# A change to a kernel

A Trainium2 kernel in Tile for eight cores. Each change is traced through the code before it is run; then its result is given, and at the end why.

## The inputs

From the reference program:

~~~python
D_MODEL = 1024
BATCH = 1
SEQ = 1024
DEPTH = 1
GDN_HEADS = 8
GDN_DK = 128
GDN_DV = 128
CONV_K = 4
CHUNK = 64
DSA_HEADS = 8
DSA_DH = 128
KV_RANK = 256
IDX_HEADS = 8
IDX_DIM = 64
TOPK_MAX = 256
Q_BLOCK = 128
NUM_BUCKETS = 32
MAX_DISTANCE = 128
EPS = 1e-6
GDN_W = GDN_HEADS * GDN_DV
DSA_W = DSA_HEADS * DSA_DH
SPLITS = (GDN_HEADS * GDN_DK, GDN_HEADS * GDN_DK, GDN_W,
          GDN_W, GDN_HEADS, GDN_HEADS,
          DSA_W, KV_RANK, DSA_W,
          IDX_HEADS * IDX_DIM, IDX_DIM, IDX_HEADS,
          2 * D_MODEL)
PROJ_W = sum(SPLITS)
kernel_name = 'hybrid_gdn_dsa_gated_merge_block'
_drawn_inputs = setup_float32
def setup_float32(seed: int = 0) -> dict:
    key = jax.random.key(0)
    ks = jax.random.split(key, 20)
    nrm = jax.random.normal
    D = D_MODEL
    x = nrm(ks[0], (BATCH, SEQ, D), jnp.float32)
    c = nrm(ks[1], (BATCH, D), jnp.float32)
    norm_g = 1.0 + 0.02 * nrm(ks[2], (DEPTH, D), jnp.float32)
    w_ada = nrm(ks[3], (DEPTH, D, 3 * D), jnp.float32) * D ** -0.5
    b_ada = 0.01 * nrm(ks[4], (DEPTH, 3 * D), jnp.float32)
    w_in = nrm(ks[5], (DEPTH, D, PROJ_W), jnp.float32) * D ** -0.5
    conv_w = nrm(ks[6], (DEPTH, CONV_K, 2 * GDN_HEADS * GDN_DK + GDN_W), jnp.float32) * CONV_K ** -0.5
    a_log = jnp.log(jax.random.uniform(ks[7], (DEPTH, GDN_HEADS), jnp.float32, 1.0, 16.0))
    dt = jnp.exp(jax.random.uniform(ks[8], (DEPTH, GDN_HEADS), jnp.float32,
                                    math.log(1e-3), math.log(1e-1)))
    dt_bias = jnp.log(jnp.expm1(dt))
    gdn_norm_g = 1.0 + 0.02 * nrm(ks[9], (DEPTH, GDN_DV), jnp.float32)
    w_o_gdn = nrm(ks[10], (DEPTH, GDN_W, D), jnp.float32) * GDN_W ** -0.5
    kv_norm_g = 1.0 + 0.02 * nrm(ks[11], (DEPTH, KV_RANK), jnp.float32)
    w_uk = nrm(ks[12], (DEPTH, KV_RANK, DSA_HEADS, DSA_DH), jnp.float32) * KV_RANK ** -0.5
    w_uv = nrm(ks[13], (DEPTH, KV_RANK, DSA_HEADS, DSA_DH), jnp.float32) * KV_RANK ** -0.5
    w_o_dsa = nrm(ks[14], (DEPTH, DSA_W, D), jnp.float32) * DSA_W ** -0.5
    w_out = nrm(ks[15], (DEPTH, D, D), jnp.float32) * D ** -0.5
    rel_bias = 0.5 * nrm(ks[16], (NUM_BUCKETS, DSA_HEADS), jnp.float32)
    final_g = 1.0 + 0.02 * nrm(ks[17], (D,), jnp.float32)
    return {'x': x, 'c': c, 'norm_g': norm_g, 'w_ada': w_ada, 'b_ada': b_ada, 'w_in': w_in,
            'conv_w': conv_w, 'a_log': a_log, 'dt_bias': dt_bias, 'gdn_norm_g': gdn_norm_g,
            'w_o_gdn': w_o_gdn, 'kv_norm_g': kv_norm_g, 'w_uk': w_uk, 'w_uv': w_uv,
            'w_o_dsa': w_o_dsa, 'w_out': w_out, 'rel_bias': rel_bias, 'final_g': final_g}
def setup_float32(seed=0):
    import zlib
    import numpy as np
    out = dict(_drawn_inputs(seed))
    spreads = {}
    factors = {'norm_g': 5.61,
     'b_ada': 6.559,
     'gdn_norm_g': 28.98,
     'kv_norm_g': 8.0,
     'rel_bias': 3.61,
     'final_g': 7.96}
    for name, (base, spread) in spreads.items():
        noise = np.random.default_rng([zlib.crc32(name.encode()), seed]).standard_normal(out[name].shape)
        drawn = base * np.exp(spread * noise) if base else spread * noise
        out[name] = __import__('jax').numpy.asarray(drawn.astype(out[name].dtype))
    for name, factor in factors.items():
        out[name] = (out[name] * factor).astype(out[name].dtype)
    return out
def setup_inputs():
    return {k: jnp.asarray(v).astype(jnp.bfloat16) for k, v in setup_float32(0).items()}
~~~

## The kernel

This version passes the check below. Parts that the changes do not touch are left out, as marked.

~~~python
import math
import numpy as np
import concourse.bass as bass
from concourse import mybir
from concourse.libnrt import PhysicalAddress, get_dma_mask_from_physical, logical_to_physical_core_id
dt = mybir.dt
F32, BF, HF = dt.float32, dt.bfloat16, dt.float16
ALU = mybir.AluOpType
ACTF = mybir.ActivationFunctionType
AX = mybir.AxisListType
GROUPS = [list(range(8))]
NEG = -1.0e30
EPS = 1e-6
N_BISECT = 12
NP = 4
QMAX = 16384.0
def input_shard_spec():
    eight = ("core_a", "core_b", "hbm")
    return {
        "w_ada": (None, None, eight),
        "b_ada": (None, eight),
        "a_log": (None, eight),
        "dt_bias": (None, eight),
    }
def _bucket(n):
    n = max(n, 0)
    if n < 16:
        return n
    v = 16 + int(np.float32(np.log(np.float32(n) / np.float32(16.0))) / np.float32(math.log(8.0)) * np.float32(16))
    return min(v, 31)
# ... lines 31 to 57 left out
def kernel(tc, ins, outs):
# ... lines 59 to 71 left out
    with es:
# ... lines 73 to 79 left out
        QO, UO, CO = 30720, 38912, 45088
        def mm(tag="d"):
            return ps.tile([128, 512], F32, name="mm" + tag, tag=tag)
        def mmh(tag="d"):
            return ps.tile([128, 1024], HF, name="mmh" + tag, tag=tag)
        def half():
            return psw.tile([128, 512], F32, name="w", tag="w")
# ... lines 87 to 89 left out
        wrm = const.tile([128, 1], F32, name="wrm")
        nc.vector.memset(wrm[:], 0.0)
        nc.scalar.activation(wrm[:], wrm[:], ACTF.Silu)
        vec = const.tile([8, 128], BF, name="vec")
        dma(out=vec[:], in_=ins["c"].rearrange("o (k p) -> (o k) p", p=128))
        c32 = const.tile([128, 256], F32, name="c32")
# ... lines 96 to 98 left out
        wada = wp.tile([128, 8, 384], BF, name="wada", offset=0)
        wav = ins["w_ada"][0].rearrange("(k p) n -> p k n", p=128)
        dma(out=wada[:, 0:4], in_=wav[:, 0:4])
        xo = act.tile([128, 1024], BF, name="xo")
        dma(out=xo[:], in_=x.rearrange("(l r) d -> l r d", r=8)[:, bass.ds(pid, 1), :].rearrange("l r d -> l (r d)"))
        dma(out=wada[:, 4:8], in_=wav[:, 4:8])
        vec1 = const.tile([14, 128], BF, name="vec1")
# ... lines 106 to 114 left out
        wkv = wp.tile([128, 8, 272], BF, name="wkv", offset=6144)
        dma(out=wkv[:, :, 0:256], in_=wink[:, :, 5136:5392])
        wg = wp.tile([128, 8, 8, 128], BF, name="wg", offset=20992)
        wgv = w_in[:, 0:4096].rearrange("(k p) (g h n) -> p k g h n", p=128, g=4, h=8)
        dma(out=wg[:, :, 1], in_=wgv[:, :, 1, bass.ds(pid, 1), :].rearrange("p k h n -> p k (h n)"))
        wki = wp.tile([128, 8, 2, 64], BF, name="wki", offset=10752)
        gate0.append(dma(out=wki[:, :, 0], in_=wink[:, :, 6928:6992]))
        gate0.append(dma(out=wkv[:, :, 256:272], in_=wink[:, :, 4096:4112]))
        alog = const.tile([128, 2], BF, name="alog")
        adma(out=alog[:, 0:1], in_=ins["a_log"][:, :].broadcast_to([128, 1]))
        adma(out=alog[:, 1:2], in_=ins["dt_bias"][:, :].broadcast_to([128, 1]))
        tpos = const.tile([128, 1], F32, name="tpos")
        dma(out=tpos[:], in_=tpos_d[:, bass.ds(pid, 1)])
        sel = const.tile([16, 2], HF, name="sel")
        dma(out=sel[:], in_=sel_d[bass.ds(pid, 1), :, :].rearrange("o p n -> (o p) n"))
        vec2 = const.tile([12, 128], BF, name="vec2")
# ... lines 131 to 134 left out
        rb = const.tile([128, 2, 8], BF, name="rb")
# ... lines 136 to 138 left out
        oh = const.tile([128, 376], HF, name="oh")
        gate0.append(dma(out=oh[:], in_=oh_d[bass.ds(pid, 1), :, :].rearrange("o p n -> (o p) n")))
        gateh.append(dma(out=wg[:, :, 0], in_=wgv[:, :, 0, bass.ds(pid, 1), :].rearrange("p k h n -> p k (h n)")))
        wqi = wp.tile([128, 8, 512], BF, name="wqi", offset=12800)
        gate3.append(dma(out=wqi[:], in_=wink[:, :, 6416:6928]))
        wwi = wp.tile([128, 8, 8], BF, name="wwi")
# ... lines 145 to 147 left out
        e48 = const.tile([80, 16], HF, name="e48")
        gate3.append(dma(out=e48[:], in_=e48_d[:, :]))
        lv = const.tile([128, 7, 128], HF, name="lv")
# ... lines 151 to 153 left out
        wuk = wp.tile([128, 2, 128], BF, name="wuk", offset=57856)
# ... lines 155 to 160 left out
        wuv = wp.tile([128, 2, 8, 128], BF, name="wuv", offset=53760)
        late.append(dma(out=wuv[:], in_=ins["w_uv"][0].rearrange("(t p) h d -> p t h d", p=128)))
        gate4 = []
        def wsq(n, o):
            v = ins[n][0].rearrange("(k p) n -> p k n", p=128)
            t = wp.tile([128, 8, 1024], BF, name=n, offset=o)
            for j in range(4):
                late.append(dma(out=t[:, 2 * j:2 * j + 2], in_=v[:, 2 * j:2 * j + 2]))
            return t
        wod = wsq("w_o_dsa", 0)
        wog = wsq("w_o_gdn", 37376)
        fg = const.tile([128, 1024], BF, name="fg")
# ... lines 173 to 176 left out
        def gate(dmas, on):
            for d in dmas:
                tc.add_manual_dep(d.ins, on.ins.name, mybir.DependencyInfo(mybir.DependencyClass.Sync, mybir.DependencyReason.DATA), reason="hold for the exchange")
        mhalf = const.tile([128, 16], F32, name="mhalf")
        nc.gpsimd.memset(mhalf[:], -0.5)
        identh = const.tile([128, 128], HF, name="identh")
        nc.vector.tensor_copy(identh[:], ident)
        identb = const.tile([128, 128], BF, name="identb")
        nc.vector.tensor_copy(identb[:], ident)
        negm = const.tile([128, 128], BF, name="negm")
        nc.vector.tensor_scalar(negm[:], tri, -1.0, -NEG, ALU.add, ALU.mult)
        ones32 = const.tile([128, 128], F32, name="ones32")
        nc.gpsimd.memset(ones32[:], 1.0)
        ones1 = const.tile([128, 1], BF, name="ones1")
        nc.gpsimd.memset(ones1[:], 1.0)
        io8 = const.tile([128, 8], F32, name="io8")
        nc.gpsimd.iota(io8[:], pattern=[[1, 8]], base=0, channel_multiplier=0, allow_small_or_imprecise_dtypes=True)
        esel = const.tile([128, 8, 8, 16], BF, name="esel")
        nc.gpsimd.tensor_copy(esel[:], identb[:].rearrange("p (b q) -> p b q", q=16).unsqueeze(2).broadcast_to([128, 8, 8, 16]))
        cols = const.tile([128, 34], F32, name="cols")
        pv = mmh()
        nc.tensor.transpose(pv[:, 0:8].bitcast(BF), vec[:], identb[0:8, 0:8])
        nc.vector.tensor_copy(cols[:, 0:8], pv[:, 0:8].bitcast(BF))
        sc = const.tile([128, 8], HF, name="sc")
        nc.scalar.activation(sc[:], cols[:, 0:8], ACTF.Silu)
        pv1 = mmh()
        nc.tensor.transpose(pv1[:, 0:14].bitcast(BF), vec1[:], identb[0:14, 0:14])
        nc.vector.tensor_copy(cols[:, 8:22], pv1[:, 0:14].bitcast(BF))
        def gather(dst, src, pat="R p f -> S p R f", rearr=False, stream=None, ns=None):
            with tc.collective(replica_groups=GROUPS, shared_outs=[dst], sems=1, stream=stream) as cc:
                (r,) = cc.sems
                kw = {"rearrange": pat} if rearr else {"repeat": pat}
                inc = cc.remote_dma_broadcast_einops(dst, src, remote_sem=r, **kw)
                cc.wait_inc(r, inc, acquire=[dst], expected_ns=ns)
        def rstd(out, ss, n, scale, eps):
            t = wk.tile([128, n], F32, name="rst%d" % n, tag="rst")
            nc.vector.tensor_scalar(t[:], ss, scale, eps, ALU.mult, ALU.add)
            nc.gpsimd.tensor_tensor(out, t[:], mhalf[:, 0:n], ALU.pow)
        junk = ar.tile([128, 1024], BF, name="junk", offset=QO)
        ssx = act.tile([128, 2], F32, name="ssx")
# ... lines 217 to 219 left out
        rx = act.tile([128, 1], F32, name="rx")
        rstd(rx[:], ssx[:, 0:1], 1, 1.0 / 1024, EPS)
        xr = wk.tile([128, 1024], HF, name="xr", tag="f4", bufs=2)
        for kk in range(2):
            nc.vector.tensor_scalar(xr[:, 512 * kk:512 * kk + 512], xo[:, 512 * kk:512 * kk + 512], rx[:], None, ALU.mult)
        xT = ar.tile([128, 1024], HF, name="xT", offset=QO + 2048)
        px = mmh("g")
        for k in range(8):
            nc.tensor.transpose(px[:, 128 * k:128 * k + 128], xr[:, 128 * k:128 * k + 128], identh[:])
        nc.vector.tensor_copy(xT[:, 0:512], px[:, 0:512])
        lx = nc.scalar.copy(xT[:, 512:1024], px[:, 512:1024])
        gate(gateh, lx)
        hTa = ar.tile([128, 8, 1024], HF, name="hTa", offset=0)
# ... lines 233 to 237 left out
        mod_own = const.tile([128, 3], F32, name="mod_own")
        mo = nc.vector.tensor_add(mod_own[:], pm[:, 0:3], cols[:, 16:19])
        gate(gate0, mo)
        mod = const.tile([128, 8, 3], F32, name="mod")
        gather(mod[:], mod_own[:], ns=1200)
        modf = mod[:].rearrange("p r j -> p (r j)")
        gg = const.tile([128, 8], F32, name="gg")
        nc.vector.scalar_tensor_tensor(gg[:], modf[:, 8:16], 1.0, cols[:, 8:16], ALU.add, ALU.mult)
        alf = act.tile([128, 2], F32, name="alf")
        nc.gpsimd.tensor_copy(alf[:], alog[:])
        ea = act.tile([128, 1], F32, name="ea")
        nc.scalar.activation(ea[:], alf[:, 0:1], ACTF.Exp)
        nc.scalar.activation(wrm[:], ea[:], ACTF.Silu)
        hT = act.tile([128, 8, 128], HF, name="hT")
# ... lines 252 to 258 left out
        gsm = const.tile([128, 8], HF, name="gsm")
        nc.gpsimd.tensor_scalar(gsm[:], modf[:, 16:24], 0.25, 0.0, ALU.mult, ALU.add)
        gd = nc.dram_tensor("gate_row", (1024,), HF)
        dma(out=gd.rearrange("(k p) -> p k", p=128), in_=gsm[:])
        gr = act.tile([128, 1024], HF, name="gr")
        late.append(dma(out=gr[:], in_=gd.rearrange("(o n) -> o n", o=1).broadcast_to([128, 1024])))
        nc.gpsimd.tensor_copy(wki[:, :, 1], wki[:, :, 0])
        kvo = act.tile([128, 512], HF, name="kvo")
# ... lines 267 to 271 left out
        for k in range(8):
            nc.tensor.matmul(pk[:, 0:128], wki[:, k].rearrange("p a b -> p (a b)"), hT[:, k], start=(k == 0), stop=(k == 7))
        nc.scalar.copy(kvo[:, 256:384], pk[:, 0:128])
        for k in range(8):
            nc.tensor.matmul(pk[0:16, 128:256], wkv[:, k, 256:272], hT[:, k], start=(k == 0), stop=(k == 7))
        nc.vector.tensor_copy(kvo[0:16, 384:512], pk[0:16, 128:256])
        ssc = act.tile([128, 1], F32, name="ssc")
        nc.scalar.activation(junk[:, 0:256], pc[:, 0:256], ACTF.Square, accum_out=ssc[:])
        rc = act.tile([128, 1], F32, name="rc")
        rstd(rc[:], ssc[:], 1, 1.0 / 256, EPS)
        ckn = act.tile([128, 256], F32, name="ckn")
# ... lines 283 to 289 left out
        kva = ar.tile([128, 8, 512], HF, name="kva", offset=16384)
        gather(kva[:], kvo[:], stream="kv", ns=4500)
        kvn = kva[:].rearrange("p r (s b q) -> p s b r q", s=4, b=8)
        ckN = act.tile([128, 2, 8, 128], HF, name="ckN")
        for t in range(2):
            nc.gpsimd.tensor_copy(ckN[:, t].rearrange("p b (r q) -> p b r q", r=8), kvn[:, t])
        kiN = act.tile([128, 8, 128], HF, name="kiN")
        nc.scalar.copy(kiN[:].rearrange("p b (r q) -> p b r q", r=8), kvn[:, 2])
        abN = act.tile([16, 8, 128], HF, name="abN")
        gate(gate2, nc.vector.tensor_copy(abN[:].rearrange("p b (q r) -> p b q r", r=8), kva[0:16, :, 384:512].rearrange("p r (b q) -> p b q r", b=8)))
# ... lines 300 to 304 left out
        with tc.issue_after(last.ins):
            for kt in (1, 2, 4, 6, 7):
                v = hTa[:, :, 128 * kt:128 * kt + 128]
                lhv = nc.vector.tensor_scalar(v, v, gg[:, kt:kt + 1], modf[:, kt:kt + 1], ALU.mult, ALU.add)
        pv2 = mmh()
        nc.tensor.transpose(pv2[:, 0:12].bitcast(BF), vec2[:], identb[0:12, 0:12])
        nc.vector.tensor_copy(cols[:, 22:34], pv2[:, 0:12].bitcast(BF))
        dg = ar.tile([128, 12, 128], HF, name="dg", offset=CO + 4224)
        with tc.issue_after(lhp.ins):
          for i in range(12):
            nc.gpsimd.tensor_scalar(dg[:, i], identh[:], cols[:, 22 + i:23 + i], 0.0, ALU.mult, ALU.add)
        up = ar.tile([128, 3, 1028], HF, name="up", offset=UO)
        nc.gpsimd.memset(up[:, :, 0:4], 0.0)
        qkv = ar.tile([128, 4, 1024], HF, name="qkv", offset=QO)
        lastm = [None]
        def proj(g, hf, tag="d"):
            p = mm(tag)
            for i, k in enumerate((1, 2, 0, 5, 4, 6, 7, 3)):
                m = nc.tensor.matmul(p[:].rearrange("p (r n) -> p r n", r=4), wg[:, k, g], hTa[:, 4 * hf:4 * hf + 4, 128 * k:128 * k + 128], start=(i == 0), stop=(i == 7))
            lastm[0] = m
            return p
        with tc.issue_after(lkv.ins):
            for g in (1, 0):
                upv = up[:, g, 4:1028].rearrange("p (b q r) -> p r b q", b=8, r=8)
                for hf in range(2):
# ... lines 330 to 332 left out
                    else:
                        nc.scalar.copy(upv[:, 4:8], p[:].rearrange("p (r b q) -> p r b q", r=4, b=8))
        lastq = lastm[0]
        pab = mm()
# ... lines 337 to 339 left out
        zz = act.tile([128, 2, 8], F32, name="zz")
        nc.vector.tensor_scalar(zz[:, 0], pabv[:, 0], alf[:, 1:2], None, ALU.add)
        nc.vector.tensor_scalar(zz[:, 1], pabv[:, 1], -1.0, None, ALU.mult)
        za = act.tile([128, 2, 8], F32, name="za")
        nc.vector.scalar_tensor_tensor(za[:], zz[:], -1.0, zz[:], ALU.mult, ALU.max)
        ltanh = nc.scalar.activation(za[:], za[:], ACTF.Tanh, scale=0.5)
        sq = ar.tile([128, 2, 1024], BF, name="sq", offset=CO + 8192)
# ... lines 347 to 357 left out
        with tc.issue_after(lastq.ins):
            qiT = act.tile([128, 4, 128], HF, name="qiT")
# ... lines 360 to 362 left out
            wis = act.tile([128, 8], F32, name="wis")
            nc.vector.tensor_copy(wis[:], pwi[:, 0:8])
            wab = act.tile([128, 8], F32, name="wab")
            nc.vector.tensor_scalar(wab[:], wis[:], -1.0, None, ALU.mult)
            nc.vector.tensor_max(wab[:], wab[:], wis[:])
            wsg = act.tile([128, 8], F32, name="wsg")
            nc.vector.tensor_scalar(wsg[:], wis[:], 0.0, None, ALU.is_ge)
            nc.vector.tensor_scalar(wsg[:], wsg[:], -2.0, 1.0, ALU.mult, ALU.add)
            dsg = act.tile([128, 8, 128], HF, name="dsg")
            for h in range(8):
                nc.vector.tensor_scalar(dsg[:, h], identh[:], wsg[:, h:h + 1], 0.0, ALU.mult, ALU.add)
            pq = mm()
            for m in range(4):
# ... lines 376 to 378 left out
            kidx = wk.tile([128, 1024], F32, name="kidx", tag="f4", bufs=2)
            nc.gpsimd.iota(kidx[:].rearrange("p (b r q) -> p b r q", b=8, r=8), pattern=[[128, 8], [1, 8], [8, 16]], base=0, channel_multiplier=0, allow_small_or_imprecise_dtypes=True)
            cmask = const.tile([128, 1024], BF, name="cmask")
        with tc.issue_after(lhv.ins):
            nc.vector.tensor_scalar(cmask[:], kidx[:], tpos[:], -NEG, ALU.is_gt, ALU.mult)
        with tc.issue_after(lhv.ins):
            rbd = const.tile([128, 8], HF, name="rbd")
            nc.vector.tensor_sub(rbd[:], rb[:, 0], rb[:, 1])
            rsel = ar.tile([128, 4 * 132], HF, name="rsel", offset=CO)
            nc.gpsimd.memset(rsel[:], 0.0)
            for g in range(4):
                gs = slice(32 * g, 32 * g + 32)
                nc.vector.tensor_copy(
                    rsel[gs].rearrange("p (m x) -> p m x", x=132)[:, :, 0:128].rearrange("p m (h y) -> p m h y", y=16)[:, :, :, g],
                    rbd[gs].unsqueeze(1).broadcast_to([32, 4, 8]))
        epst = const.tile([128, 1], F32, name="epst")
        nc.gpsimd.memset(epst[:], EPS)
        halft = const.tile([128, 1], F32, name="halft")
        nc.gpsimd.memset(halft[:], 0.5)
        gp = nc.gpsimd
        ex = ar.tile([80, 16, 128], BF, name="ex", offset=20480)
        gp.tensor_copy(ex[:], e48[:].unsqueeze(2).broadcast_to([80, 16, 128]))
        with tc.issue_after(lsil.ins):
            nc.scalar.activation(za[:], za[:], ACTF.Ln, scale=0.5, bias=halft[:])
            lss = act.tile([128, 16], F32, name="lss")
            nc.scalar.activation(lss[:], pss[:, 0:16], ACTF.Ln, bias=epst[:])
        with tc.issue_after(lsil.ins):
            sp = act.tile([128, 2, 8], F32, name="sp")
            nc.vector.scalar_tensor_tensor(sp[:], zz[:], 0.0, za[:], ALU.max, ALU.subtract)
            pdc = pss[:, 32:48]
            nc.tensor.matmul(pdc[:, 0:8], tri, sp[:, 0], start=True, stop=True)
            nc.tensor.matmul(pdc[:, 8:16], ones32[:], sp[:, 0], start=True, stop=True)
            dd = act.tile([128, 2, 8], F32, name="dd")
            nc.vector.tensor_scalar(dd[:].rearrange("p a b -> p (a b)"), pdc[:, 0:16], ea[:], -1.0, ALU.mult, ALU.mult)
            l5 = act.tile([128, 5, 16], BF, name="l5")
            e16 = act.tile([128, 16], F32, name="e16")
            lr = act.tile([128, 16], F32, name="lr")
            gp.tensor_tensor(e16[:, 0:8], dd[:, 0], sp[:, 1], ALU.subtract)
            gp.tensor_scalar(e16[:, 8:16], dd[:, 0], 1.0, -0.5 * math.log(128.0), ALU.mult, ALU.add)
            gp.tensor_copy(l5[:, 0], e16[:])
            gp.tensor_tensor(lr[:], e16[:], l5[:, 0], ALU.subtract)
            gp.tensor_copy(l5[:, 1], lr[:])
            gp.tensor_tensor(lr[:], lr[:], l5[:, 1], ALU.subtract)
            gp.tensor_copy(l5[:, 2], lr[:])
        with tc.issue_after(lsil.ins):
            gp.tensor_scalar(lss[:], lss[:], -0.5, 0.0, ALU.mult, ALU.add)
            gp.tensor_copy(l5[:, 3], lss[:])
            gp.tensor_tensor(l5[:, 4], lss[:], l5[:, 3], ALU.subtract)
        def logs():
            plt = pss[0:80, 256:320].bitcast(BF)
            nc.tensor.transpose(plt, l5[:].rearrange("p a b -> p (a b)"), identb[:])
            lT = act.tile([80, 128], BF, name="lT")
            nc.scalar.copy(lT[:], plt)
            lk = act.tile([128, 8], F32, name="lk")
            lcat = act.tile([128, 4, 8], F32, name="lcat")
            gp.tensor_tensor(lk[:], lss[:, 0:8], dd[:, 0], ALU.subtract)
            gp.tensor_tensor(lcat[:, 0:2].rearrange("p a b -> p (a b)"), lss[:], e16[:], ALU.add)
            gp.tensor_tensor(lcat[:, 2], lk[:], dd[:, 1], ALU.add)
            gp.tensor_copy(lcat[:, 3], dd[:, 1])
            ecat = act.tile([128, 4, 8], F32, name="ecat")
            beta = act.tile([128, 8], F32, name="beta")
            return lT, lk, lcat, ecat, beta
        sps = []
        for hf in range(2):
            if hf == 1:
                lT, lk, lcat, ecat, beta = logs()
            sps.append(half())
            for h in range(0, 8, 2):
                tg = "dg"[(h // 2) % 2]
                pds = [mm(tg), mm(tg)]
                for j in range(2):
                    lo = 64 * j
                    nc.tensor.matmul(pds[j][:], qiT[lo:lo + 64, h // 2], kiN[lo:lo + 64, 4 * hf:4 * hf + 4].rearrange("p b n -> p (b n)"), start=True, stop=True)
                for j in range(2):
                    rl = wk.tile([128, 512], HF, name="rl", tag="rl", bufs=4)
                    if j == 1:
                        lrelu = nc.scalar.activation(rl[:], pds[j][:], ACTF.Relu, scale=wab[:, h + j:h + j + 1])
                    else:
                        nc.vector.tensor_scalar(rl[:], pds[j][:], 0.0, wab[:, h + j:h + j + 1], ALU.max, ALU.mult)
                    nc.tensor.matmul(sps[hf][:], dsg[:, h + j], rl[:], start=(h + j == 0), stop=(h + j == 7))
        with tc.issue_after(lrelu.ins):
            nc.scalar.activation(ecat[:], lcat[:], ACTF.Exp)
            nc.scalar.activation(beta[:], sp[:, 1], ACTF.Exp, scale=-1.0)
            gp.tensor_scalar(beta[:], beta[:], 0.5, 0.0, ALU.mult, ALU.add)
        with tc.issue_after(lastq.ins):
            pb = mm()
            for m in range(4):
                nc.tensor.matmul(pb[:, 0:256], rsel[:, 128 * m:128 * m + 128], oh[:, 8 * (15 - 4 * m):8 * (15 - 4 * m) + 256], start=(m == 0), stop=(m == 3))
            bias = const.tile([128, 256], HF, name="bias")
            nc.vector.tensor_copy(bias[:].rearrange("p (a r q) -> p a r q", a=2, r=8), pb[:, 0:256].rearrange("p (a q r) -> p a r q", a=2, r=8))
        upv = up[:, 2, 4:1028].rearrange("p (b q r) -> p r b q", b=8, r=8)
        for hf in range(2):
            p = proj(2, hf, "d")
            if hf == 0:
                nc.vector.tensor_copy(upv[:, 0:4], p[:].rearrange("p (r b q) -> p r b q", r=4, b=8))
            else:
                nc.scalar.copy(upv[:, 4:8], p[:].rearrange("p (r b q) -> p r b q", r=4, b=8))
        smx = act.tile([128, 1], F32, name="smx")
        smn = act.tile([128, 1], F32, name="smn")
        rm2 = act.tile([128, 4], F32, name="rm2")
        for hf in range(2):
            nc.vector.tensor_reduce(rm2[:, hf:hf + 1], sps[hf][:], AX.X, ALU.max)
            nc.vector.tensor_reduce(rm2[:, 2 + hf:3 + hf], sps[hf][:], AX.X, ALU.min)
        nc.vector.tensor_max(smx[:], rm2[:, 0:1], rm2[:, 1:2])
        nc.vector.tensor_tensor(smn[:], rm2[:, 2:3], rm2[:, 3:4], ALU.min)
        tsb = wk.tile([128, 1024], F32, name="tsb", tag="f4", bufs=2)
        for hf in range(2):
            sl = slice(512 * hf, 512 * hf + 512)
            nc.vector.scalar_tensor_tensor(tsb[:, sl], sps[hf][:], smn[:], cmask[:, sl], ALU.subtract, ALU.add)
        rng = act.tile([128, 1], F32, name="rng")
        nc.vector.tensor_sub(rng[:], smx[:], smn[:])
        nc.vector.tensor_scalar(rng[:], rng[:], 1.0e-30, 1.0 / QMAX, ALU.max, ALU.mult)
        nc.vector.reciprocal(rng[:], rng[:])
        tq = act.tile([128, 1024], dt.int16, name="tq")
        nc.vector.tensor_scalar(tq[:], tsb[:], rng[:], 32000.0, ALU.mult, ALU.min)
        mid = act.tile([128, 1], F32, name="mid")
        nc.vector.memset(mid[:], 0.5 * QMAX)
        cnt = act.tile([128, 1], F32, name="cnt")
        stp = act.tile([128, 1], F32, name="stp")
        mb = act.tile([128, 1024], BF, name="mb")
        jc = mb
        def bisect(n):
            nc.vector.tensor_scalar(jc[:], tq[:], mid[:], None, ALU.is_le, ALU.add, accum_out=cnt[:])
            nc.vector.tensor_scalar(stp[:], cnt[:], 255.5, -QMAX * 0.5 ** n, ALU.is_ge, ALU.mult)
            nc.vector.scalar_tensor_tensor(mid[:], stp[:], QMAX * 0.5 ** min(n + 1, N_BISECT), mid[:], ALU.add, ALU.add)
        def threshold():
            usb = wk.tile([128, 1024], F32, name="usb", tag="f4", bufs=2)
            nc.vector.tensor_scalar(jc[:], tq[:], mid[:], None, ALU.is_le, ALU.add, accum_out=cnt[:])
            nc.vector.scalar_tensor_tensor(usb[:], tq[:], mid[:], tsb[:], ALU.is_le, ALU.mult)
            nc.vector.tensor_scalar(cnt[:], cnt[:], -256.0, 0.0, ALU.add, ALU.max)
            nc.vector.tensor_scalar(cnt[:], cnt[:], 7.0, None, ALU.min)
            m8 = act.tile([128, 8], F32, name="m8")
            nc.vector.max(m8[:], usb[:])
            j8 = act.tile([128, 8], F32, name="j8")
            thr = act.tile([128, 1], F32, name="thr")
            nc.vector.scalar_tensor_tensor(j8[:], io8[:], cnt[:], m8[:], ALU.is_equal, ALU.mult, accum_out=thr[:])
            nc.vector.tensor_scalar(mb[:], tsb[:], thr[:], NEG, ALU.is_gt, ALU.mult)
        for n in range(1, 4):
            bisect(n)
        def vproj():
            for hf in range(2):
                sl = slice(512 * hf, 512 * hf + 512)
                pcv = mm()
                for j in range(4):
                    nc.tensor.matmul(pcv[:], dg[:, 3 * j + 2], up[:, 2, 512 * hf + 1 + j:512 * hf + 513 + j], start=(j == 0), stop=(j == 3))
                th = wk.tile([128, 512], HF, name="th", tag="rl", bufs=4)
                nc.scalar.activation(th[:], pcv[:], ACTF.Tanh, scale=0.5)
                nc.vector.scalar_tensor_tensor(qkv[:, 2, sl], th[:], 1.0, pcv[:], ALU.add, ALU.mult)
        Yf = ar.tile([128, 8, 128], HF, name="Yf", offset=CO)
        atT = ar.tile([128, 8, 128], HF, name="atT", offset=CO + 2048)
        id4 = identh[:].unsqueeze(1).broadcast_to([128, 4, 128])
        def expo(which, hf, tag):
            pe = mm(tag)
            nc.tensor.matmul(pe[:].rearrange("p (a b) -> p a b", a=4), identb[:], negm[:].unsqueeze(1).broadcast_to([128, 4, 128]), start=True, stop=False)
            for b4 in range(4):
                nc.tensor.matmul(pe[:, 128 * b4:128 * b4 + 128], ex[:, 8 * which + 4 * hf + b4], lT[:], start=False, stop=(b4 == 3))
            e = wk.tile([128, 512], F32, name="eE", tag="eE", bufs=3)
            for b4 in range(4):
                b = 4 * hf + b4
                nc.scalar.activation(e[:, 128 * b4:128 * b4 + 128], pe[:, 128 * b4:128 * b4 + 128], ACTF.Exp, bias=lk[:, b:b + 1])
            return e
        bX, bY, bB = [None, None], [None, None], [None, None]
        for hf in range(2):
            pkk = mm("g")
            for b4 in range(4):
                b = 4 * hf + b4
                nc.tensor.matmul(pkk[:, 128 * b4:128 * b4 + 128], qkv[:, 1, 128 * b:128 * b + 128], qkv[:, 1, 128 * b:128 * b + 128], start=True, stop=True)
            e = expo(0, hf, "g")
            B = wk.tile([128, 4, 128], HF, name="B", tag="B", bufs=2)
            nc.vector.tensor_mul(B[:].rearrange("p a b -> p (a b)"), pkk[:], e[:])
            bB[hf] = B
            B0 = wk.tile([128, 4, 128], HF, name="B0", tag="B0", bufs=2)
            nc.vector.tensor_mul(B0[:], B[:], lv[:, 0].unsqueeze(1).broadcast_to([128, 4, 128]))
            p1 = mm("g")
            for b4 in range(4):
                nc.tensor.matmul(p1[:, 128 * b4:128 * b4 + 128], B0[:, b4], identh[:], start=True, stop=True)
            X = wk.tile([128, 4, 128], HF, name="X", tag="X", bufs=4)
            nc.vector.tensor_sub(X[:], id4, p1[:].rearrange("p (a b) -> p a b", a=4))
            Y = wk.tile([128, 4, 128], HF, name="Y", tag="Y", bufs=4)
            nc.vector.tensor_sub(Y[:], id4, B0[:])
            bX[hf], bY[hf] = X, Y
        kvb = ar.tile([128, 8, 2, 128], HF, name="kvb", offset=CO + 4096)
        kd = ar.tile([128, 8, 128], HF, name="kd", offset=CO + 8192)
        BS = {1: (4, 5, 6), 2: (7, 8, 9), 3: (10, 11), 4: (12,), 5: (), 6: ()}
        for s in range(1, 7):
            for hf in range(2):
                X, Y = bX[hf], bY[hf]
                Bs = wk.tile([128, 4, 128], HF, name="Bs", tag="Bs", bufs=5)
                nc.gpsimd.tensor_mul(Bs[:], bB[hf][:], lv[:, s].unsqueeze(1).broadcast_to([128, 4, 128]))
                pm1 = half()
                for b4 in range(4):
                    nc.tensor.matmul(pm1[:, 128 * b4:128 * b4 + 128], Bs[:, b4], X[:, b4], start=True, stop=True)
                M1 = wk.tile([128, 4, 128], HF, name="M1", tag="M1", bufs=2)
                nc.scalar.activation(M1[:].rearrange("p a b -> p (a b)"), pm1[:], ACTF.Copy, scale=-1.0)
                if s < 6:
                    pX = mm("g")
                    for b4 in range(4):
                        nc.tensor.matmul(pX[:, 128 * b4:128 * b4 + 128], Y[:, b4], M1[:, b4], start=True, stop=True)
                    Xn = wk.tile([128, 4, 128], HF, name="X", tag="X", bufs=4)
                    nc.vector.tensor_add(Xn[:].rearrange("p a b -> p (a b)"), X[:].rearrange("p a b -> p (a b)"), pX[:])
                pY = mm("g")
                for b4 in range(4):
                    o = pY[:, 128 * b4:128 * b4 + 128]
                    nc.tensor.matmul(o, identh[:], Y[:, b4], start=True, stop=False)
                    nc.tensor.matmul(o, M1[:, b4], Y[:, b4], start=False, stop=True)
                if s < 6:
                    Yn = wk.tile([128, 4, 128], HF, name="Y", tag="Y", bufs=4)
                    nc.scalar.copy(Yn[:].rearrange("p a b -> p (a b)"), pY[:])
                    bX[hf], bY[hf] = Xn, Yn
                else:
                    nc.scalar.copy(Yf[:, 4 * hf:4 * hf + 4].rearrange("p a b -> p (a b)"), pY[:])
            if s == 1:
                vproj()
            for n in BS[s]:
                bisect(n)
            if s == 4:
                threshold()
            if s in (1, 2):
                for hf in (s - 1,):
                    e = expo(1, hf, "g")
                    pkq = mm("g")
                    for b4 in range(4):
                        b = 4 * hf + b4
                        nc.tensor.matmul(pkq[:, 128 * b4:128 * b4 + 128], qkv[:, 1, 128 * b:128 * b + 128], qkv[:, 0, 128 * b:128 * b + 128], start=True, stop=True)
                    nc.vector.tensor_mul(atT[:, 4 * hf:4 * hf + 4].rearrange("p a b -> p (a b)"), pkq[:], e[:])
            if s == 3:
                pt = mmh("g")
                for b in range(8):
                    nc.tensor.transpose(pt[:, 128 * b:128 * b + 128], qkv[:, 1, 128 * b:128 * b + 128], identh[:])
                ptv = pt[:].rearrange("p (b n) -> p b n", b=8)
                nc.vector.tensor_mul(kvb[:, :, 0], ptv, ecat[:, 0].unsqueeze(2).broadcast_to([128, 8, 128]))
                nc.vector.tensor_mul(kd[:], ptv, ecat[:, 2].unsqueeze(2).broadcast_to([128, 8, 128]))
            if s == 4:
                pt2 = mmh("g")
                for b in range(8):
                    nc.tensor.transpose(pt2[:, 128 * b:128 * b + 128], qkv[:, 2, 128 * b:128 * b + 128], identh[:])
                nc.vector.tensor_mul(kvb[:, :, 1], pt2[:].rearrange("p (b n) -> p b n", b=8), beta[:].unsqueeze(2).broadcast_to([128, 8, 128]))
        for hf in range(2):
            pe = mm("g")
            for b4 in range(4):
                nc.tensor.matmul(pe[:, 128 * b4:128 * b4 + 128], ex[:, 8 + 4 * hf + b4], lT[:], start=True, stop=True)
            eq = wk.tile([128, 512], HF, name="eq", tag="eE", bufs=3)
            nc.scalar.activation(eq[:], pe[:], ACTF.Exp)
            sl = slice(512 * hf, 512 * hf + 512)
            nc.vector.tensor_mul(qkv[:, 0, sl], qkv[:, 0, sl], eq[:])
        on = ar.tile([128, 8, 128], HF, name="on", offset=CO + 6144)
        oas = ar.tile([128, 8, 128], BF, name="oas", offset=UO + 4096)
        jg = dsg[:, 0]
        for b in range(1, 7):
            nc.gpsimd.tensor_scalar(dsg[:, b], identh[:], ecat[:, 3, b:b + 1], 0.0, ALU.mult, ALU.add)
        oss = act.tile([128, 8], F32, name="oss")
        ro = act.tile([128, 8], F32, name="ro")
        WU = ar.tile([128, 8, 2, 128], HF, name="WU", offset=UO)
        for j in range(4):
            p = mm("g")
            for b in (2 * j, 2 * j + 1):
                nc.tensor.matmul(p[:, 256 * (b % 2):256 * (b % 2) + 256], Yf[:, b], kvb[:, b].rearrange("p a n -> p (a n)"), start=True, stop=True)
            (nc.scalar.copy, nc.vector.tensor_copy)[j % 2](WU[:, 2 * j:2 * j + 2].rearrange("p b a n -> p (b a n)"), p[:])
        AT = ar.tile([128, 8, 128], HF, name="AT", offset=CO + 10240)
        for hf in range(2):
            p = mm("g")
            for b4 in range(4):
                nc.tensor.matmul(p[:, 128 * b4:128 * b4 + 128], WU[:, 4 * hf + b4, 0], kd[:, 4 * hf + b4], start=True, stop=True)
            nc.scalar.activation(AT[:, 4 * hf:4 * hf + 4].rearrange("p a b -> p (a b)"), p[:], ACTF.Copy, scale=-1.0)
        SS = []
        pSs = [mm("g"), mm("g")]
        for b in range(7):
            pS = pSs[b // 4][:, 128 * (b % 4):128 * (b % 4) + 128]
            nc.tensor.matmul(pS, kd[:, b], WU[:, b, 1], start=True, stop=(b == 0))
            if b > 0:
                nc.tensor.matmul(pS, dsg[:, b], SS[-1][:], start=False, stop=False)
                nc.tensor.matmul(pS, AT[:, b], SS[-1][:], start=False, stop=True)
            n16 = wk.tile([128, 128], HF, name="S16", tag="S16", bufs=7)
            nc.vector.tensor_copy(n16[:], pS)
            SS.append(n16)
        for hf in range(2):
            p = mm("g")
            for b4 in range(4):
                nc.tensor.matmul(p[:, 128 * b4:128 * b4 + 128], WU[:, 4 * hf + b4, 0], atT[:, 4 * hf + b4], start=True, stop=True)
            sl = slice(512 * hf, 512 * hf + 512)
            nc.vector.tensor_sub(qkv[:, 0, sl], qkv[:, 0, sl], p[:])
        pos = []
        for hf in range(2):
            po = mm("g")
            pos.append(po)
            for b4 in range(4):
                b = 4 * hf + b4
                o = po[:, 128 * b4:128 * b4 + 128]
                nc.tensor.matmul(o, atT[:, b], WU[:, b, 1], start=True, stop=(b == 0))
                if b > 0:
                    nc.tensor.matmul(o, qkv[:, 0, 128 * b:128 * b + 128], SS[b - 1][:], start=False, stop=True)
                nc.scalar.activation(jg, o, ACTF.Square, accum_out=oss[:, b:b + 1])
        pend = tc.cur_priority
        wukT = act.tile([128, 2, 128], BF, name="wukT")
        pu = mmh()
        for t in range(2):
            nc.tensor.transpose(pu[:, 128 * t:128 * t + 128].bitcast(BF), wuk[:, t], identb[:])
        nc.vector.tensor_scalar(wukT[:].rearrange("p t n -> p (t n)"), pu[:, 0:256].bitcast(BF), 128.0 ** -0.5, None, ALU.mult)
        qbT = ar.tile([128, 1024], HF, name="qbT", offset=24576)
        for hf in range(2):
            p = proj(4, hf)
            nc.any.tensor_copy(qbT[:, 512 * hf:512 * hf + 512], p[:])
        qls = ar.tile([128, 8, 2, 128], HF, name="qls", offset=16384)
        for t in range(2):
            for hf in range(2):
                p = mm()
                nc.tensor.matmul(p[:], wukT[:, t], qbT[:, 512 * hf:512 * hf + 512], start=True, stop=True)
                nc.any.tensor_copy(qls[:, 4 * hf:4 * hf + 4, t], p[:].rearrange("p (r n) -> p r n", r=4))
        qlr = act.tile([128, 8, 2, 128], HF, name="qlr")
        gather(qlr[:].rearrange("p h t n -> p h (t n)"), qls[:].rearrange("p h t n -> p h (t n)"), "R p S f -> S p R f", True, stream="q", ns=1000)
        qlT = act.tile([128, 2, 8, 8, 16], HF, name="qlT")
        for t in range(2):
            (nc.vector.tensor_copy, nc.scalar.copy)[t](qlT[:, t].rearrange("p b h q -> p h b q"), qlr[:, :, t].rearrange("p h (b q) -> p h b q", b=8))
        ckt = [hT, kiN]
        for t in range(2):
            p = mmh()
            for b in range(8):
                nc.tensor.transpose(p[:, 128 * b:128 * b + 128], ckN[:, t, b], identh[:])
            nc.any.tensor_copy(ckt[t][:].rearrange("p b n -> p (b n)"), p[:])
        olT = ar.tile([128, 2, 8, 8, 16], HF, name="olT", offset=16384)
        held = {}
        def attend_a(b, tag="w"):
            P = wk.tile([128, 1024], HF, name="P", tag="eE", bufs=3)
            st = wk.tile([128, 10], F32, name="st", tag="st", bufs=3)
            nmx, sm, fr, nm = st[:, 0:2], st[:, 2:4], st[:, 4:6], st[:, 6:10]
            spans = [(c0, min(c0 + 4, b + 1)) for c0 in range(0, b + 1, 4)]
            for i, (c0, c1) in enumerate(spans):
                L = half() if tag == "w" else mm(tag)
                o = L[:, 0:128 * (c1 - c0)]
                for t in range(2):
                    nc.tensor.matmul(o, qlT[:, t, b].rearrange("p h q -> p (h q)"), ckN[:, t, c0:c1].rearrange("p b n -> p (b n)"), start=(t == 0), stop=False)
                for kb in range(max(c0, b - 1), c1):
                    bo = 128 if kb == b else 0
                    nc.tensor.matmul(L[:, 128 * (kb - c0):128 * (kb - c0) + 128], identh[:], bias[:, bo:bo + 128], start=False, stop=False)
                nc.tensor.matmul(o, esel[:, b].rearrange("p h q -> p (h q)"), mb[:, 128 * c0:128 * c1], start=False, stop=True)
                nc.vector.tensor_reduce(nmx[:, i:i + 1], o, AX.X, ALU.max, negate=True)
                nc.scalar.activation(P[:, 128 * c0:128 * c1], o, ACTF.Exp, bias=nmx[:, i:i + 1], accum_out=sm[:, i:i + 1])
            if len(spans) == 2:
                nc.vector.tensor_tensor(nm[:, 0:1], nmx[:, 0:1], nmx[:, 1:2], ALU.min)
                nc.scalar.activation(fr, nmx, ACTF.Exp, bias=nm[:, 0:1], scale=-1.0)
                nc.vector.scalar_tensor_tensor(nm[:, 2:4], fr, 1.0, sm, ALU.mult, ALU.mult, accum_out=nm[:, 1:2])
                nc.vector.reciprocal(nm[:, 1:2], nm[:, 1:2])
                nc.vector.tensor_scalar(fr, fr, nm[:, 1:2], None, ALU.mult)
            else:
                nc.vector.reciprocal(fr[:, 0:1], sm[:, 0:1])
            held[b] = (P, fr, spans)
        def attend_b(b):
            P, fr, spans = held[b]
            PT = wk.tile([128, 1024], HF, name="PT", tag="f4", bufs=2)
            pp = mmh()
            n = 128 * (b + 1)
            for i, (c0, c1) in enumerate(spans):
                nc.vector.tensor_scalar(P[:, 128 * c0:128 * c1], P[:, 128 * c0:128 * c1], fr[:, i:i + 1], None, ALU.mult)
                for kb in range(c0, c1):
                    nc.tensor.transpose(pp[:, 128 * kb:128 * kb + 128], P[:, 128 * kb:128 * kb + 128], identh[:])
            nc.any.tensor_copy(PT[:, 0:n], pp[:, 0:n])
            po = mm()
            for t in range(2):
                for kb in range(b + 1):
                    nc.tensor.matmul(po[:, 128 * t:128 * t + 128], ckt[t][:, kb], PT[:, 128 * kb:128 * kb + 128], start=(kb == 0), stop=(kb == b))
            nc.any.tensor_copy(olT[:, :, b].rearrange("p t h q -> p t (h q)"), po[:, 0:256].rearrange("p (t n) -> p t n", t=2))
        def fill_z(hf):
            p = proj(3, hf)
            th = wk.tile([128, 512], HF, name="th", tag="rl", bufs=4)
            nc.scalar.activation(th[:], p[:], ACTF.Tanh, scale=0.5)
            nc.vector.scalar_tensor_tensor(qkv[:, 3, 512 * hf:512 * hf + 512], th[:], 1.0, p[:], ALU.add, ALU.mult)
        zgs = ar.tile([128, 8, 384], HF, name="zgs", offset=24576)
        def fill_zb(hf):
            p = proj(5, hf)
            th = wk.tile([128, 512], HF, name="th", tag="rl", bufs=4)
            nc.scalar.activation(th[:], p[:], ACTF.Tanh, scale=0.5)
            nc.vector.scalar_tensor_tensor(zgs[:, 4 * hf:4 * hf + 4, 0:128], th[:].rearrange("p (r n) -> p r n", r=4), 1.0, p[:].rearrange("p (r n) -> p r n", r=4), ALU.add, ALU.mult)
        def fill_g(r2):
            p = mm()
            for j in range(2):
                for k in range(8):
                    nc.tensor.matmul(p[:, 256 * j:256 * j + 256].rearrange("p (g n) -> p g n", g=2), hTa[:, 2 * r2 + j, 128 * k:128 * k + 128], wg[:, k, 6:8], start=(k == 0), stop=(k == 7))
            nc.scalar.activation(zgs[:, 2 * r2:2 * r2 + 2, 128:384], p[:].rearrange("p (r n) -> p r n", r=2), ACTF.Tanh, scale=0.5)
        fill_z(0)
        fill_z(1)
        fill_zb(0)
        fill_zb(1)
        fill_g(0)
        fill_g(1)
        attend_a(7)
        attend_a(6)
        fill_g(2)
        fill_g(3)
        zgr = act.tile([128, 8, 384], HF, name="zgr")
        gather(zgr[:], zgs[:], "R p S f -> S p R f", True, stream="z", ns=3000)
        attend_b(7)
        attend_a(5)
        attend_b(6)
        attend_a(4)
        attend_b(5)
        hp2 = tc.high_priority(offset=tc.cur_priority - pend)
        hp2.__enter__()
        for h4 in range(2):
            c4 = slice(4 * h4, 4 * h4 + 4)
            rstd(ro[:, c4], oss[:, c4], 4, 1.0 / 128, EPS)
            nc.vector.tensor_mul(on[:, c4], pos[h4][:].rearrange("p (b n) -> p b n", b=4), ro[:, c4].unsqueeze(2).broadcast_to([128, 4, 128]))
            poT = mmh("g")
            for b4 in range(4):
                nc.tensor.transpose(poT[:, 128 * b4:128 * b4 + 128], on[:, 4 * h4 + b4], identh[:])
            loas = nc.vector.scalar_tensor_tensor(
                oas[:].rearrange("p r (b q) -> p r b q", b=8)[:, :, c4],
                poT[:, 0:512].rearrange("p (b q r) -> p r b q", b=4, r=8), cols[:, 21:22],
                qkv[:, 3].rearrange("p (r b q) -> p r b q", r=8, b=8)[:, :, c4], ALU.mult, ALU.mult)
        gate(gate4, loas)
        oaT = act.tile([128, 8, 128], BF, name="oaT")
# ... lines 789 to 794 left out
        mbv = ar.tile([128, 1024], BF, name="mbv", offset=QO)
        mga = ar.tile([128, 1024], BF, name="mga", offset=QO + 2048)
# ... lines 797 to 802 left out
        obg = ar.tile([128, 8, 128], BF, name="obg", offset=UO)
# ... lines 804 to 819 left out
        mT = ar.tile([128, 8, 128], BF, name="mT", offset=CO)
        for i in range(2):
            p = mm("g")
            for k4 in range(4):
                k = 4 * i + k4
                o = p[:, 128 * k4:128 * k4 + 128]
                nc.tensor.matmul(o, mbv[:, 128 * k:128 * k + 128], identb[:], start=True, stop=False)
                nc.tensor.matmul(o, mga[:, 128 * k:128 * k + 128], identb[:], start=False, stop=True)
            if i == 0:
                nc.vector.tensor_copy(mT[:, 0:4].rearrange("p a b -> p (a b)"), p[:])
            else:
                nc.scalar.copy(mT[:, 4:8].rearrange("p a b -> p (a b)"), p[:])
        yf = ar.tile([128, 1024], F32, name="yf", offset=CO + 6144)
        junk2 = ar.tile([128, 1024], BF, name="junk2", offset=QO)
        ssy = act.tile([128, 4], F32, name="ssy")
        for i, (c0, c1) in enumerate(((0, 512), (512, 768), (768, 1024))):
            sl = slice(c0, c1)
            p = mm()
            o = p[:, 0:c1 - c0]
            nc.tensor.matmul(o, identb[:], xo[:, sl], start=True, stop=False)
            for k in range(8):
                nc.tensor.matmul(o, mT[:, k], wgt[:, k, sl], start=False, stop=(k == 7))
            nc.scalar.activation(junk2[:, sl], o, ACTF.Square, accum_out=ssy[:, i:i + 1])
            if i < 2:
                nc.vector.tensor_mul(yf[:, sl], o, fg[:, sl])
        nc.vector.tensor_add(ssy[:, 0:1], ssy[:, 0:1], ssy[:, 1:2])
        sst = act.tile([128, 1], F32, name="sst")
        nc.vector.tensor_add(sst[:], ssy[:, 0:1], ssy[:, 2:3])
        ry = act.tile([128, 1], F32, name="ry")
        rstd(ry[:], sst[:], 1, 1.0 / 1024, EPS)
        nc.vector.tensor_mul(yf[:, sl], o, fg[:, sl])
        yo = ar.tile([128, 1024], BF, name="yo", offset=CO + 10240)
# ... lines 852 to 854 left out
        fin = wp.tile([128, NP, 8, 1024 // NP], BF, name="fin", offset=0)
        def route(src, node):
            dst = logical_to_physical_core_id(src - src % 8, node, trn_type="TRN2")
            own = logical_to_physical_core_id(src, node, trn_type="TRN2")
            return PhysicalAddress.from_phys(dst), get_dma_mask_from_physical(own, dst)
# ... lines 860 to 875 left out
~~~

## The check

Each version is built for the chip and then run in the instruction-level simulator with its race detector on. The run must end, and the outputs must be finite and agree with the reference within bounds. A version can fail by a data race, a semaphore race, a deadlock, NaN or inf, wrong values, a read of memory that it has not written, or a refusal by the build. The simulator fills memory that was never written with NaN and refuses most reads of bytes that still belong to an earlier tile. Tile gives a tile its slot at its first write; tiles of one tag take their slots in the order in which the code first writes them, while other ready work may be reordered; a deadlock over slots is found when the kernel is built.

## Change 1, to the kernel above

~~~diff
--- before.py
+++ after.py
@@ -576,23 +576,20 @@
                         nc.tensor.matmul(pX[:, 128 * b4:128 * b4 + 128], Y[:, b4], M1[:, b4], start=True, stop=True)
                     Xn = wk.tile([128, 4, 128], HF, name="X", tag="X", bufs=4)
                     nc.vector.tensor_add(Xn[:].rearrange("p a b -> p (a b)"), X[:].rearrange("p a b -> p (a b)"), pX[:])
-                pY = mm("g")
-                for b4 in range(4):
-                    o = pY[:, 128 * b4:128 * b4 + 128]
-                    nc.tensor.matmul(o, identh[:], Y[:, b4], start=True, stop=False)
-                    nc.tensor.matmul(o, M1[:, b4], Y[:, b4], start=False, stop=True)
                 if s < 6:
+                    pY = mmh("g")
+                    for b4 in range(4):
+                        nc.tensor.transpose(pY[:, 128 * b4:128 * b4 + 128], Xn[:, b4], identh[:])
                     Yn = wk.tile([128, 4, 128], HF, name="Y", tag="Y", bufs=4)
-                    nc.scalar.copy(Yn[:].rearrange("p a b -> p (a b)"), pY[:])
+                    nc.scalar.copy(Yn[:].rearrange("p a b -> p (a b)"), pY[:, 0:512])
                     bX[hf], bY[hf] = Xn, Yn
                 else:
+                    pY = mm("g")
+                    for b4 in range(4):
+                        o = pY[:, 128 * b4:128 * b4 + 128]
+                        nc.tensor.matmul(o, identh[:], Y[:, b4], start=True, stop=False)
+                        nc.tensor.matmul(o, M1[:, b4], Y[:, b4], start=False, stop=True)
                     nc.scalar.copy(Yf[:, 4 * hf:4 * hf + 4].rearrange("p a b -> p (a b)"), pY[:])
-            if s == 1:
-                vproj()
-            for n in BS[s]:
-                bisect(n)
-            if s == 4:
-                threshold()
             if s in (1, 2):
                 for hf in (s - 1,):
                     e = expo(1, hf, "g")
~~~

### Trace

1. The diff, hunk by hunk (one hunk, several parts).
 - The four-trip block making pY with `mm("g")` (F32, identh and M1 products) leaves the common path of the s/hf loop.
 - In `if s < 6:` pY becomes `mmh("g")` ([128,1024] HF), filled by four transposes of `Xn[:, b4]`. `Yn` (tag "Y", bufs=4) is copied from `pY[:, 0:512]`.
 - In the else branch (s == 6) the old product block stands unchanged before the `Yf` copy.
 - After the hf loop these are removed: `if s == 1: vproj()`, `for n in BS[s]: bisect(n)`, `if s == 4: threshold()`. Tiles concerned are qkv[:, 2], pcv (tag "d"), th (tag "rl"), mid/cnt/stp, mb, usb (tag "f4"), m8, j8 and thr.

2. Shapes and legality of the new transposes. `Xn[:, b4]` is [128,128] HF in SBUF, identh is [128,128] HF, and the output is 128 HF columns of PSUM. A TensorE transpose writes the input dtype, so HF into HF fits. PE writes 2-byte elements two at a time as one word; the runs start at elements 0, 128, 256, 384 (bytes 0, 256, 512, 768), each on a 4-byte boundary with length 128, so every element lands at its own address. The tile is 2048 bytes, one bank, the same size as `mm("g")` with 512 F32. The copy reads columns 0..511, exactly the four transposes. Each transpose clears the bank's bits, but nothing accumulates in that bank, so no partial sum is lost.

3. Is the algebra still right? At the start `X = id4 - p1` with p1 = B0ᵀ, and `Y = id4 - B0`, so X = Yᵀ. `pm1` is BsᵀX, M1 = -BsᵀX, pX = YᵀM1, and Xn = X + YᵀM1. The old Yn was Y + M1ᵀY. Xnᵀ = Xᵀ + M1ᵀY = Y + M1ᵀY, the same value. Xn is rounded to HF before the transpose, where before the sum was rounded from PSUM; that is one HF rounding either way. For s = 1, middle trip s = 3 and s = 5, Xn is assigned inside the earlier `if s < 6:` of the same trip. At s = 6, Xn is not touched and the else branch uses Y and M1 of this trip. The transposition holds.

4. Slots and order of tag "g". Trip s=1, hf=0: pX first written, read by the Xn add, then pY first written by transposes that need Xn. The new pY depends on pX's reader, while pX depends only on Y and M1. Even with a single slot, pX would be released by the add before pY's first write. So no slot cycle arises. Tag "X", bufs=4: the previous X of that hf is last read by the add and pm1, as before. Tag "Y": Y is last read by the pX product. Both release earlier or at the same place. Waits between PE, VectorE and ScalarE come from Tile's tracking of reads and writes.

5. Now the removed calls. Who writes what `vproj` wrote? Its last line is `nc.vector.scalar_tensor_tensor(qkv[:, 2, sl], th[:], 1.0, pcv[:], ALU.add, ALU.mult)`, for sl = 0:512 and 512:1024. `def vproj()` remains, but the only printed call was `vproj()` under `if s == 1`. That call is gone, so the function never runs.

6. Other printed writers of qkv: `qkv[:, 0, sl]` (times eq, minus p) and `qkv[:, 3, 512 * hf:...]` in `fill_z`. Lines 347 to 357, which are left out, follow `sq` of shape [128, 2, 1024] and come before `up[:, 2]` is filled by `p = proj(2, hf, "d")`. The values plane of the convolution input is therefore not available there, and a write of qkv[:, 2] there would have no source. `up[:, 2, 4:1028]` is still written, but its only convolution is inside vproj.

7. Readers of qkv[:, 2]. At s == 4: `nc.tensor.transpose(pt2[:, 128 * b:128 * b + 128], qkv[:, 2, 128 * b:128 * b + 128], identh[:])` for b = 0..7. First trip b = 0 reads elements 0..127 of plane 2, b = 3 reads 384..511, and b = 7 reads 896..1023. None of them has a writer under the name qkv.

8. Which bytes are those? qkv is at QO = 30720 and takes 4 × 2048 = 8192 bytes, to 38912. Plane 2 is 34816..36863. Earlier printed arena tiles near it are junk at 30720..32767 and xT at 32768..34815. xT ends exactly where plane 2 begins. hTa is 0..16383, kva 16384..24575, ex 20480..24575, and up starts at 38912. So no printed tile puts data in 34816..36863 before the read. If some unseen tile did, the read would be of another tile's data.

9. What follows if the read is let through? NaN fill passes into pt2, on which `kvb[:, :, 1]`, `WU[:, b, 1]`, the SS chain, `on` and the output depend. NaN would thus appear too, but as the consequence of the unwritten read.

10. Removed `bisect` for n = 4..12 and `threshold`. mb is `jc`, still written by bisect 1..3 as 0/1 of `tq <= mid`. After n = 3 it holds 1.0 for chosen keys and 0 for the others. `attend_a` adds it through `esel` and `mb[:, 128 * c0:128 * c1]` where 0 or NEG was meant. The causal and top-k mask disappears, so block b = 7 attends to all its keys, future ones included. This is finite but wrong; mb itself is written, so no unwritten read arises here. m8, j8, thr and usb have no first write and no reader. PT (tag "f4") takes its slot after tsb's last reader, the `tq` line, so that tag still moves.

11. Was a wait lost with the removed blocks? Only waits of the removed instructions and waits on them. qkv plane 2 now has no producer for a reader to wait on, so no order can repair step 7.

12. Weighing. The Y transpose is sound. Two faults are certain on every schedule: unwritten qkv[:, 2] read by the s == 4 transposes, and mb left as a 0/1 indicator. The former is met first, well before attention, and before any output can be compared. The forecast is a read of memory never written, with NaN spreading only as its effect.

Verdict before the run: it reads memory that it has not written, or goes out of bounds (chance of passing: 2 in 100).

### Result

The version produced NaN or inf.

~~~text
concourse.bass_interp.WorkerFailure: Worker process crashed during simulation: 1 (exit code 1), 2 (exit code 1), 3 (exit code 1), 4 (exit code 1), 5 (exit code 1), 6 (exit code 1), 8 (exit code 1)
Worker 1 raised bass_rust.NonfiniteError: mmhg_1038 has 131072 nan elements, 100%
(The other workers' errors are in this exception's `raised`, and on stderr.)
~~~

## Trying a fix

Steps 5 to 7 found the missing writer, and step 9 its result: `mmhg_1038` matches `pt2`, whose 131072 elements are 128 × 1024, transposed from unwritten `qkv[:, 2]`. A repair must restore `vproj()`, plus the bisections and `threshold()` whose loss step 10 found.

~~~diff
--- before.py
+++ after.py
@@ -591,4 +591,10 @@
                         nc.tensor.matmul(o, M1[:, b4], Y[:, b4], start=False, stop=True)
                     nc.scalar.copy(Yf[:, 4 * hf:4 * hf + 4].rearrange("p a b -> p (a b)"), pY[:])
+            if s == 1:
+                vproj()
+            for n in BS[s]:
+                bisect(n)
+            if s == 4:
+                threshold()
             if s in (1, 2):
                 for hf in (s - 1,):
~~~

`vproj()` again writes both halves of `qkv[:, 2]` before the `s == 4` transposes, and `threshold()` writes the real mask into `mb` after bisection 12. The transposes of `Xn` stay. Each reads a finished `Xn`, fits one bank in half floats, and only its written 512 columns are copied. The remaining risk is rounding: Y now inherits the rounding of X, which should be small. No slot cycle appears, since `pX` is released before `pY` needs a slot. Chance of passing: 92 in 100.

The patched version passed the check.

The patched version passed, though not run on a chip: the restored calls cure the fault and add no order beyond what the code had before the change. Step 10's second fault is mended by the same edit. The transposes of `Xn` stay, so only the accidental deletions are given up. No run tested `vproj()`, the bisections and `threshold()` apart, nor shows how much the rounding moved. No other printed place needs mending.

## Why change 1 failed

A reader needs a writer that is called, and defining a helper writes nothing; the code settles this, and the stated NaN fill settles what is read instead. Before the change, the call under `if s == 1:` came three trips of `s` ahead of the reader.

On a chip the harm is real, not run: the convolved values are never computed, so `pt2` transposes leftover bytes, and the attention mask is wrong.

The trace in hindsight. The trace reached the real cause, but its named outcome differs from the report: step 12's "a read of memory never written, with NaN spreading only as its effect" is false about what is reported, which is a `NonfiniteError` at the PSUM tile and no refused read. Steps 5 and 7 decided the case. The NaN in all of the tile fits fill in the plane of step 8, not another tile's finite data. Steps 6 and 8 rested partly on left-out lines. Step 10's second fault, the unfinished `mb`, is absent from the patched version. Steps 2 to 4, which cleared the new transposes, are supported by the pass.

To carry over. When a diff rewrites part of a loop, list every call that it deletes, and check that each buffer which the called helper writes still gets, before each later reader, the value that the reader needs.
